# A change to a kernel

A Trainium2 kernel in Tile. Each change is traced through the code before it is run; then its result is given, and at the end why.

## The inputs

From the reference program:

~~~python
D_MODEL = 1024
BATCH = 1
SEQ = 256
DEPTH = 2
HEAD_DIM = 64
EPS = 1e-6
SWA_Q_HEADS = 8
SWA_KV_HEADS = 2
SWA_GROUP = SWA_Q_HEADS // SWA_KV_HEADS
WINDOW = 128
BLOCK = 128
SWA_WIDTH = SWA_Q_HEADS * HEAD_DIM
KV_WIDTH = SWA_KV_HEADS * HEAD_DIM
SSM_WIDTH = D_MODEL // 2
SSM_GROUP_CH = 16
SSM_GROUPS = SSM_WIDTH // SSM_GROUP_CH
SSM_STATE = 64
DT_MIN = 0.001
DT_MAX = 0.1
EVEN_IN = SWA_WIDTH + 2 * KV_WIDTH + SSM_WIDTH
EVEN_MIX = SWA_WIDTH + SSM_WIDTH
SB_HEADS = D_MODEL // HEAD_DIM
SB_WIDTH = SB_HEADS * HEAD_DIM
SB_BLOCK = 128
D_FF = -(-8 * D_MODEL // (3 * 256)) * 256
N_EVEN = (DEPTH + 1) // 2
N_ODD = DEPTH // 2
DEPTH_2 = 1
M_HEADS = 4
M_HEAD_DIM = 128
M_WIDTH = M_HEADS * M_HEAD_DIM
CONV_W = 4
CHUNK = 128
A_HEADS = 8
A_HEAD_DIM = 64
A_WIDTH = A_HEADS * A_HEAD_DIM
DIL_PATTERNS = ((128, 1), (512, 4), (2048, 16))
N_BUCKETS = 32
MAX_DISTANCE = 2048
MIX_WIDTH = M_WIDTH + A_WIDTH
IN_COLS = 3 * M_WIDTH + 2 * M_HEADS + 3 * A_WIDTH
PEER_HEADS = 8
def setup_inputs(seed=0):
    out = dict(first_inputs(seed))
    for name, value in second_inputs(seed + 1).items():
        if name != "x":
            out[name + "_2"] = value
    return out
def setup_inputs(seed=0):
    import zlib
    import numpy as np
    out = dict(_drawn_inputs(seed))
    spreads = {}
    factors = {'even_norm': 7.186,
     'q_norm': 8.0,
     'k_norm': 8.0,
     'sinks': 4.777,
     'ssm_a_re': 8.0,
     'ssm_b_re': 3.072,
     'ssm_b_im': 3.118,
     'ssm_c_re': 3.052,
     'ssm_c_im': 3.043,
     'ssm_b_glu': 8.0,
     'odd_norm': 4.078,
     'norm1_g_2': 4.67,
     'conv_b_2': 6.433,
     'ig_b_2': 200.0,
     'mh_norm_g_2': 8.0,
     'skip_m_2': 8.0,
     'qn_g_2': 8.0,
     'kn_g_2': 8.0,
     'norm2_g_2': 8.0,
     'w_query_2': 5.814,
     'sub_keys1_2': 5.986,
     'sub_keys2_2': 5.9,
     'expert_u_2': 6.449,
     'expert_v_2': 5.792}
    for name, (base, spread) in spreads.items():
        noise = np.random.default_rng([zlib.crc32(name.encode()), seed]).standard_normal(out[name].shape)
        drawn = base * np.exp(spread * noise) if base else spread * noise
        out[name] = __import__('jax').numpy.asarray(drawn.astype(out[name].dtype))
    for name, factor in factors.items():
        out[name] = (out[name] * factor).astype(out[name].dtype)
    return out
~~~

## The kernel

This version passes the check below. Parts that the changes do not touch are left out, as marked.

~~~python
import math
from contextlib import ExitStack
import numpy as np
import concourse.bass as bass
import concourse.tile as tile
from concourse import mybir
from concourse._compat import with_exitstack
F32 = mybir.dt.float32
F32R = mybir.dt.float32r
BF16 = mybir.dt.bfloat16
I32 = mybir.dt.int32
U32 = mybir.dt.uint32
AF = mybir.ActivationFunctionType
OP = mybir.AluOpType
AX = mybir.AxisListType
# ... lines 16 to 39 left out
NW = 232
# ... lines 41 to 45 left out
def tile_kernel(ctx: ExitStack, tc: tile.TileContext, x, w, eu, ev, pp, cst, rows, ifb, wif, bias, wqk, subk, out, stage=99, dbg=None):
    nc = tc.nc
    dbg = dbg or {}
    A = nc.scalar
    V = nc.vector
    G = nc.gpsimd
    T = nc.tensor
    S = nc.sync
    def act(o, i, f, **k):
        return A.activation(o, i, f, **k)
    def cp(o, i):
        return A.activation(o, i, AF.Copy)
    def tt(o, a, b, op, e=None):
        return (e or V).tensor_tensor(o, a, b, op=op)
    def mul(o, a, b, e=None):
        return tt(o, a, b, OP.mult, e)
    def add(o, a, b, e=None):
        return tt(o, a, b, OP.add, e)
    def sub(o, a, b, e=None):
        return tt(o, a, b, OP.subtract, e)
    def ts(o, a, s1, s2, op0, op1=None, e=None):
        if op1 is None:
            return (e or V).tensor_scalar(o, a, s1, None, op0=op0)
        return (e or V).tensor_scalar(o, a, s1, s2, op0=op0, op1=op1)
    def stt(o, a, s, b, op0, op1, **k):
        return V.scalar_tensor_tensor(o, a, s, b, op0=op0, op1=op1, **k)
    consts = ctx.enter_context(tc.tile_pool(name="consts", bufs=1))
    acts = ctx.enter_context(tc.tile_pool(name="acts", bufs=1))
    ring = ctx.enter_context(tc.tile_pool(name="ring", bufs=1))
    dram = ctx.enter_context(tc.tile_pool(name="dram", bufs=1, space=DRAM))
    psum = ctx.enter_context(tc.tile_pool(name="psum", bufs=1, space=PSUM))
    def bank(name="mm", bufs=4):
        return psum.tile([128, 512], F32, name=name, tag=name, bufs=bufs)
    class Stream:
        def __init__(self, ap, pool, nraw, tag, nh):
            self.ap, self.pool, self.nraw, self.tag, self.nh = ap, pool, nraw, tag, nh
            self.i = 0
            self.ahead = []
        def prefetch(self, into=None, e=None):
            self.ahead.append(self.load(into, e))
        def next(self):
            return self.ahead.pop(0) if self.ahead else self.load()
        def load(self, into=None, e=None):
            r = self.pool.tile([128, 1024], F32, name="raw", tag="raw", bufs=self.nraw)
            S.dma_start(r, self.ap[self.i])
            self.i += 1
            hi, lo = into or (ring.tile([128, 1024], F32R, name=n_, tag=n_, bufs=self.nh) for n_ in ("whi", "wlo"))
            cp(hi, r)
            self.last = sub(lo, r, hi.bitcast(F32), e)
            return hi, lo
    def split(hi, lo, src, eng_hi="a"):
        if eng_hi == "a":
            cp(hi, src)
        else:
            V.tensor_copy(hi, src)
        sub(lo, src, hi.bitcast(F32))
    xh = acts.tile([128, 8, 256], F32R, name="xh")
    xl = acts.tile([128, 8, 256], F32R, name="xl")
# ... lines 104 to 122 left out
    ident = C("ident")
# ... lines 124 to 126 left out
        (q or A).dma_start(t, bass.AP(tensor=rows.tensor, offset=rows.offset + a, ap=[[0, 128], [1, b - a]]))
        return t
    W = Stream(w, ring, 4, "w", 3)
# ... lines 130 to 137 left out
        V.tensor_copy(bfp(0), C("ident"))
        for n_, k_ in ((1, "mstrict"), (2, "mincl")):
# ... lines 140 to 155 left out
    def prep(gain, kind, acc=None, chunks=(), bufs=(), table=None, late=()):
# ... lines 157 to 176 left out
        def chunk_mm(j, hf, i):
            sl = slice(j * 128, (j + 1) * 128)
# ... lines 179 to 184 left out
        def xs(u):
            for j in range(2):
                sl = slice(j * 128, (j + 1) * 128)
# ... lines 188 to 286 left out
    def mm_ws(p, hi, lo, off, kn, rh, rl, stride=128):
        seq = ((hi, rh), (lo, rh), (hi, rl))
        for a, (l, r) in enumerate(seq):
            for k in range(kn):
                T.matmul(p, l[:, off + k * stride:off + k * stride + 128], r[:, k, :],
                         start=(a == 0 and k == 0), stop=(a == 2 and k == kn - 1))
    def mm_xs(p, xhi, xlo, hi, lo, first, last):
        T.matmul(p, xhi, hi, start=first, stop=False)
        T.matmul(p, xlo, hi, start=False, stop=False)
        T.matmul(p, xhi, lo, start=False, stop=last)
    def xs_block(n=512, tag="mm", hook=None, ps=None, es=()):
        per = 1024 // n
        for u in range(2 if ps else 0, 8 // per):
            ps = ps or [bank(tag), bank(tag)]
            hi, lo = W.next()
            if hook:
                W.prefetch(e=es[u] if es else None)
            for kk in range(per):
                k = u * per + kk
                for j in range(2):
                    sl = slice(j * 128, (j + 1) * 128)
# ... lines 308 to 316 left out
    def out_chunks(acc, os, first, last):
        ws = [W.next() for _ in os]
        for j in range(2):
            sl = slice(j * 128, (j + 1) * 128)
            for i, (oh, ol) in enumerate(os):
                hi, lo = ws[i]
# ... lines 323 to 328 left out
    def even_layer(_):
# ... lines 330 to 347 left out
        def exp_f32(o, x_):
            ni = st.tile([128, 16], I32, name="eni", tag="eni")
            nf, r_, q_ = (st.tile([128, 16], F32, name=n_, tag=n_) for n_ in ("enf", "er", "eq"))
# ... lines 351 to 385 left out
        def cmul(orr, oii, ar_, ai_, br_, bi_, shape, e=None):
            n_ = int(np.prod(shape[1:]))
# ... lines 388 to 413 left out
        lm1, den, wr, wi, t0, t1 = (t16(n) for n in ("lm1", "den", "wr", "wi", "t0", "t1"))
# ... lines 415 to 433 left out
        for m in (2, 3):
            hi, lo = W.next()
# ... lines 436 to 449 left out
        for d_ in range(LC):
# ... lines 451 to 521 left out
        with tc.manual_schedule(engines={mybir.EngineType.PE, mybir.EngineType.DVE, mybir.EngineType.Activation, mybir.EngineType.Pool}):
# ... lines 523 to 537 left out
    def even_core(sb, r, qp, kvp, ssq, kn_g, sk, bcd, cbd, clr, clr0, clr1, u4, uP, ec, es_, rho_t, dbt):
# ... lines 539 to 544 left out
        qT = sb.tile([128, 4, 256], F32, name="qT", tag="qT")
# ... lines 546 to 565 left out
        def heads_T(j):
            js = slice(j * 128, (j + 1) * 128)
# ... lines 568 to 573 left out
        def scores(j, b):
            n = 128 * (j + 1)
            js = slice(j * 128, (j + 1) * 128)
# ... lines 577 to 585 left out
        def smax(j, b):
            n, per, pb = 128 * (j + 1), 4 // (j + 1), at[j]["pb%d" % b]
            if b == 0:
                for k, w_ in (("mx", 8), ("nm", 8), ("e8", 8), ("den", 8)):
                    at[j][k] = sb.tile([128, w_], F32, name=k, tag=k + "8", bufs=2)
                at[j]["sc"] = sb.tile([128, 8, n], F32, name="sc", tag=("bcd0", "sc")[j])
# ... lines 592 to 597 left out
        def exps(j, b):
            n, per, pb = 128 * (j + 1), 4 // (j + 1), at[j]["pb%d" % b]
            for a_ in range(2):
                for i in range(per):
                    h = 2 * (per * b + i) + a_
                    act(at[j]["sc"][:, h, :n], pb[a_][:, i * n:(i + 1) * n], AF.Exp, bias=at[j]["nm"][:, h:h + 1],
                        accum_out=at[j]["den"][:, h:h + 1])
# ... lines 605 to 631 left out
        def out_split(j):
            js = slice(j * 128, (j + 1) * 128)
# ... lines 634 to 648 left out
        tk = [None]
        def taps():
            p = bank()
            for m in range(4):
                for i in range(2):
                    for q in range(4):
                        T.matmul(p[q * 32:(q + 1) * 32, m * 128:(m + 1) * 128],
                                 cbd[:, i, 4 * m + q].rearrange("p h q -> p (h q)"),
                                 bcd[i][:, 4 * m + q].rearrange("p j h q -> p (j h q)"), start=i == 0, stop=i == 1,
                                 skip_group_check=True)
            tk[0] = sb.tile([128, 4, 128], F32, name="tk", tag="bcd1")
# ... lines 660 to 665 left out
        def scan_ops(half):
# ... lines 667 to 670 left out
            if half == 0:
                g_ = [wk.tile([128, 2, 512], F32, name="g", tag="nxn", bufs=2) for _ in range(2)]
                g1, g2, g3, g4 = g_[0][:, 0], g_[0][:, 1], g_[1][:, 0], g_[1][:, 1]
                e = V
            else:
                g_ = sb.tile([128, 4, 512], F32, name="g", tag="cmG")
                g1, g2, g3, g4 = (g_[:, k] for k in range(4))
# ... lines 678 to 785 left out
        acc = out_accum()
# ... lines 787 to 805 left out
        for m in range(4):
            if m % 2 == 0:
                hi, lo = W.next()
# ... lines 809 to 821 left out
    def ffn(nxt, gain, kind, table=None):
        es = ExitStack()
        sb = es.enter_context(tc.tile_pool(name="ff", bufs=1))
        r, first = nxt
        pend = []
        def unit():
            hi, lo = W.next()
# ... lines 829 to 844 left out
        for f in range(1, 22):
            pg = unit()
# ... lines 847 to 855 left out
        bufs = [tuple(sb.tile([128, 1024], F32R, name="%s%d" % (n_, i)) for n_ in ("nwh", "nwl")) for i in range(2)]
# ... lines 857 to 859 left out
    def odd_layer(nxt):
        r, first = nxt
# ... lines 862 to 867 left out
        def proj():
            hi, lo = W.next()
# ... lines 870 to 877 left out
        def query(p):
            qT = sb.tile([128, 256], F32, name="oqT", tag="oqT", bufs=2)
# ... lines 880 to 904 left out
        def low(spl, sh):
            sl = sb.tile([128, 384], F32R, name="osl", tag="osl", bufs=4)
# ... lines 907 to 933 left out
        bufs = [tuple(sb.tile([128, 1024], F32R, name="%s%d" % (n_, i)) for n_ in ("nwh", "nwl")) for i in range(2)]
        with tc.manual_schedule(engines={mybir.EngineType.PE, mybir.EngineType.DVE, mybir.EngineType.Activation}):
# ... lines 936 to 943 left out
            qT = query(proj())
            for c in range(8):
# ... lines 946 to 955 left out
                sl = [low(*t) for t in zip(spl, sh)]
                if c < 7:
                    qp = proj()
                    qT = query(qp)
# ... lines 960 to 972 left out
    def mix2(nxt):
        r, first = nxt
        es = ExitStack()
        sb = es.enter_context(tc.tile_pool(name="m2", bufs=1))
        das = ExitStack()
        H8 = lambda t: t.rearrange("p (h d) -> p h d", d=64)
        H4 = lambda t: t.rearrange("p (h d) -> p h d", h=4)
        da = das.enter_context(tc.tile_pool(name="da", bufs=1))
        qn_g, kn_g = (row_b(n, da, S) for n in ("qn", "kn"))
        bias_t = da.tile([128, 8, 256], F32, name="bias_t")
        S.dma_start(bias_t, bias)
        lnm = load_c("lnm", da)
        G.tensor_tensor(bias_t, bias_t, lnm[:, None, :].to_broadcast([128, 8, 256]), op=OP.add)
        exp4, reset = load_c("exp4", sb, 4), load_c("reset", sb, 4)
        cvt = sb.tile([128, 20], F32, name="cvt")
        S.dma_start(cvt, pp[:, PP["cw"][0]:PP["cb"][1]])
        wqk_t = sb.tile([128, 8, 128], F32, name="wqk_t")
        S.dma_start(wqk_t, wqk)
        wif_r = sb.tile([128, 4, 129], F32, name="wif_r", tag="ht", bufs=2).rearrange("p a b -> p (a b)")[:, 0:288]
        S.dma_start(wif_r, wif)
        mh_g, sk_g = (row_b(n, sb, S) for n in ("mh", "skip"))
        ssq = da.tile([128, 2, 16], F32, name="ssq2")
        def squares(ps, o_):
            for j in range(2):
                sq = da.tile([128, 8, 64], F32, name="sq2", tag="sq2", bufs=2)
                act(sq, H8(ps[j]), AF.Square)
                V.tensor_reduce(ssq[:, j, o_:o_ + 8], sq, axis=AX.X, op=OP.add)
# ... lines 1000 to 1006 left out
        def heads(j):
            for which, ps in ((1, kp), (0, qp)):
                qn = da.tile([128, 8, 64], F32, name="qn2", tag="qn2%d" % which, bufs=1)
                mul(qn, H8(ps[j]), rq3[:, j, which * 8:which * 8 + 8, None].to_broadcast([128, 8, 64]))
# ... lines 1011 to 1013 left out
        def heads_T(j):
            for which, dst in ((0, aqT), (1, akT)):
                p = transpose4([at[j][which][:, 2 * i:2 * i + 2].rearrange("p a b -> p (a b)") for i in range(4)], "acc")
                cp(dst[:, :, j * 128:(j + 1) * 128], p.rearrange("p (c t) -> p c t", c=4))
        def scores(j, half):
            n = 128 * (j + 1)
            if half == 0:
                at[j]["sc"] = da.tile([128, 8, n], F32, name="asc%d" % j)
                at[j]["nm"] = da.tile([128, 8], F32, name="nm", tag="nm", bufs=2)
            sc, nm = at[j]["sc"], at[j]["nm"]
            hs = slice(4 * half, 4 * half + 4)
            for i in (2 * half, 2 * half + 1):
                for a in range(2):
                    p = bank("acc")
                    rr = slice(a * 64, (a + 1) * 64)
                    T.matmul(p[:, :n], aqT[rr, i, j * 128:(j + 1) * 128], akT[rr, i, :n], start=True, stop=True)
                    stt(sc[:, 2 * i + a], p[:, :n], 0.125, bias_t[:, 2 * i + a, 256 - n:], OP.mult, OP.add)
            V.tensor_reduce(nm[:, hs], sc[:, hs], axis=AX.X, op=OP.max, negate=True)
        def exps(j, half):
            sc, nm = at[j]["sc"], at[j]["nm"]
# ... lines 1034 to 1037 left out
            hs = slice(4 * half, 4 * half + 4)
            for h in range(4 * half, 4 * half + 4):
                act(sc[:, h], sc[:, h], AF.Exp, bias=nm[:, h:h + 1], accum_out=den[:, h:h + 1])
            V.reciprocal(rd[:, hs], den[:, hs])
        def scaled(j, half):
            for h in range(4 * half, 4 * half + 4):
                act(at[j]["sc"][:, h], at[j]["sc"][:, h], AF.Copy, scale=at[j]["rd"][:, h:h + 1])
        def probs_T(j, i):
            pt = wk.tile([128, 8, 128], F32, name="pt", tag="nxn", bufs=2)
            for q in range(2):
                p = transpose4([at[j]["sc"][:, 4 * q + k, i * 128:(i + 1) * 128] for k in range(4)], "acc")
                cp(pt[:, 4 * q:4 * q + 4], p.rearrange("p (h t) -> p h t", h=4))
            at[j]["pt%d" % i] = pt
        def values(j, i):
            if i == 0:
                at[j]["po"] = bank()
            for h in range(8):
                a = h % 2
                T.matmul(at[j]["po"][a * 64:(a + 1) * 64, h // 2 * 128:(h // 2 + 1) * 128], av[:, i, h, :],
                         at[j]["pt%d" % i][:, h], start=i == 0 and h < 2, stop=i == j, skip_group_check=True)
        aoh = sb.tile([128, 4, 256], F32R, name="aoh")
        aol = sb.tile([128, 4, 256], F32R, name="aol")
        def out_split(j):
            js = slice(j * 128, (j + 1) * 128)
            split(aoh[:, :, js], aol[:, :, js], at[j]["po"].rearrange("p (c t) -> p c t", c=4))
        cT = sb.tile([128, 4, 256], F32, name="cT")
        wih, wil = (sb.tile([128, 4, 128], F32R, name=n_, tag="D", bufs=2).rearrange("p a b -> p (a b)")[:, 0:288]
                    for n_ in ("wih", "wil"))
        split(wih, wil, wif_r)
        PE1 = (G, G, None, None)
        def conv_mm():
            hi, lo = W.next()
            W.prefetch()
            p = bank()
            mm_ws(p[:, :256], hi, lo, 0, 8, xh, xl)
            return p
        cy = {}
        def conv(m, p):
# ... lines 1076 to 1080 left out
            ts(y, u[:, 0:256], cw(0), None, OP.mult)
            for i in range(1, 4):
                stt(y, u[:, i:i + 256], cw(i), y, OP.mult, OP.add)
            cy[m] = y
        def silu(m):
            act(cT[:, m], cy.pop(m), AF.Silu, bias=cvt[:, 16 + m:17 + m])
# ... lines 1087 to 1091 left out
        def gates():
            p = bank()
            seq = ((wih, xh), (wih, xl), (wil, xh))
# ... lines 1095 to 1097 left out
            gp.append(p)
        gp = []
        def gates_ev():
            p = gp[0]
            mul(ig, p[0:4, 0:256], rb[0:4])
            ts(ig, ig, ifb_t[:, 0:1], None, OP.add)
            mul(fg, p[32:36, 0:256], rb[32:36])
            ts(fg, fg, ifb_t[:, 1:2], None, OP.add)
# ... lines 1106 to 1109 left out
        def gates_scan():
            stt(ls, fg, 0.0, ab, OP.min, OP.subtract)
            V.tensor_tensor_scan(bcum, reset, ls, 0.0, op0=OP.mult, op1=OP.add)
            sub(ra, ig, bcum)
            V.tensor_tensor_scan(rM[:, 0:128], one, ra[:, 0:128], 0.0, op0=OP.mult, op1=OP.max)
            add(m1, bcum[:, 127:128], rM[:, 127:128])
            V.tensor_tensor_scan(rM[:, 128:256], one, ra[:, 128:256], m1, op0=OP.mult, op1=OP.max)
            ts(negM, rM, -1.0, None, OP.mult)
# ... lines 1118 to 1122 left out
        def gates_col():
            p = bank("acc")
            for i, s_ in enumerate((ra[:, 0:128], ra[:, 128:256], em[:, 0:128], em[:, 128:256], iw, w0)):
                T.transpose(p[:, i * 4:(i + 1) * 4], s_, ident[:4, :4])
            V.tensor_copy(col, p[:, 0:24].rearrange("p (a h) -> p a h", a=6))
        qT = sb.tile([128, 4, 256], F32, name="mqT")
# ... lines 1129 to 1131 left out
        def qk(h):
            p = bank("acc")
            T.matmul(p[:, 0:256], wqk_t[:, h], cT[:, h], start=True, stop=True)
            T.matmul(p[:, 256:512], wqk_t[:, 4 + h], cT[:, h], start=True, stop=True)
            cp(qT[:, h], p[:, 0:256])
            act(kT[:, h], p[:, 256:512], AF.Copy, scale=ks)
        def k_chunk():
            p = bank("acc")
# ... lines 1140 to 1142 left out
            mul(k0, k0, col[:, 5, :, None].to_broadcast([128, 4, 128]))
# ... lines 1144 to 1151 left out
        def state():
            for hp in range(2):
                p = bank("acc")
# ... lines 1155 to 1157 left out
                cp(cst1[:, 2 * hp:2 * hp + 2], p[:, 0:258].rearrange("p (h d) -> p h d", h=2))
        def decay(c):
            t0 = slice(c * 128, (c + 1) * 128)
            p = bank("acc")
            for h in range(4):
                T.matmul(p[:, h * 128:(h + 1) * 128], exp4[:, h * 128:(h + 1) * 128], negM[:, t0], start=h == 0, stop=False,
                         skip_group_check=True)
                T.matmul(p[:, h * 128:(h + 1) * 128], bfp(0), bfp(2), start=False, stop=True, skip_group_check=True)
# ... lines 1166 to 1168 left out
            p = bank("acc")
            for h in range(4):
                T.matmul(p[:, h * 128:(h + 1) * 128], kT[:, h, t0], qT[:, h, t0], start=True, stop=True)
            mul(D, D, H4(p))
            ch[c]["D"] = D
        def chunk(c):
            t0 = slice(c * 128, (c + 1) * 128)
            D = ch[c]["D"]
            ht = sb.tile([128, 4, 129], F32, name="ht", tag="ht", bufs=2)
            for hp in range(2):
                p = bank("acc")
# ... lines 1180 to 1182 left out
                p3 = p[:, 0:258].rearrange("p (h d) -> p h d", h=2)
                if c == 0:
                    cp(ht[:, 2 * hp:2 * hp + 2], p3)
                else:
                    pi_ = bank("acc")
                    for a in range(2):
                        h = 2 * hp + a
                        T.matmul(pi_[:, a * 129:(a + 1) * 129], qT[:, h, t0], cst1[:, h], start=True, stop=True)
                    mul(ht[:, 2 * hp:2 * hp + 2], pi_[:, 0:258].rearrange("p (h d) -> p h d", h=2),
                        col[:, 4, 2 * hp:2 * hp + 2, None].to_broadcast([128, 2, 129]))
                    add(ht[:, 2 * hp:2 * hp + 2], ht[:, 2 * hp:2 * hp + 2], p3)
            ch[c]["ht"] = ht
        def chunk_norm(c):
# ... lines 1196 to 1198 left out
            for h in range(4):
                act(hsq[:, h], ht[:, h, 0:128], AF.Square, accum_out=hss[:, c, h:h + 1])
            tt(dn, dn, col[:, 2 + c], OP.max)
# ... lines 1202 to 1205 left out
        def head_norm():
            mul(hv, f2(hdn), f2(hdn), G)
            mul(hv, hv, f2(hss), G)
            ts(hv, hv, 1.0 / 128, EPS, OP.mult, OP.add, G)
# ... lines 1210 to 1223 left out
        def gated(c):
            hn = ch[c]["hn"]
            mul(hn, hn, sz[:, c])
            if "ym" in dbg:
                S.dma_start(dbg["ym"][c * 128:(c + 1) * 128, :], hn)
        def gated_T(c):
            hn = ch[c]["hn"]
            t0 = slice(c * 128, (c + 1) * 128)
            p = transpose4([hn[:, h * 128:(h + 1) * 128] for h in range(4)])
            split(yh_[:, :, t0], yl_[:, :, t0], p.rearrange("p (c t) -> p c t", c=4))
# ... lines 1234 to 1236 left out
        def hooks(*ps):
            it = iter(ps)
            return lambda: run(*next(it, ()))
        F = lambda f, *a: (lambda: f(*a))
        with tc.manual_schedule(engines={mybir.EngineType.PE, mybir.EngineType.DVE, mybir.EngineType.Activation}):
            V.memset(one, 1.0)
            V.memset(vE[:, :, :, 128:129], 1.0)
            qp = xs_block(512, "acc", hooks(), first)
            squares(qp, 0)
            rbs = []
            kp = xs_block(512, "acc", hooks((), (F(lambda: rbs.append(rows_of(r))),)))
# ... lines 1248 to 1257 left out
            p2 = conv_mm()
            silu(1)
            gates()
            heads_T(0)
            heads(1)
            conv(2, p2)
            p3 = conv_mm()
            silu(2)
            heads_T(1)
            conv(3, p3)
            ps = xs_block(512, "mm", hooks((F(silu, 3), F(A.preload_act_table_set, "natural_log_exp_and_others"), F(gates_ev), F(scores, 0, 0)),
# ... lines 1269 to 1273 left out
            ps = xs_block(512, "mm", hooks((F(qk, 0), F(qk, 1), F(gates_col), F(scaled, 0, 1)), (F(qk, 2), F(qk, 3), F(exps, 1, 0)),
# ... lines 1275 to 1278 left out
            ps = xs_block(512, "mm", hooks((F(state), F(decay, 1), F(scaled, 1, 1)), (F(chunk, 0), F(probs_T, 0, 0), F(chunk_norm, 0)),
# ... lines 1280 to 1283 left out
            das.close()
            sb = es.enter_context(tc.tile_pool(name="m2w", bufs=1))
            bufs = [tuple(sb.tile([128, 1024], F32R, name="%s%d" % (n_, i)) for n_ in ("nwh", "nwl")) for i in range(2)]
# ... lines 1287 to 1308 left out
        es.close()
        return nxt
    def finish_early():
        for j in range(2):
            S.dma_start(out[j * 128:(j + 1) * 128, :], xt[j])
    steps = [even_layer, lambda n: ffn(n, "odd_norm", "xs", "natural_log_exp_and_others"), odd_layer, lambda n: ffn(n, "norm1", "xs"), mix2]
    W_START = [0, 20, 86, 118, 184]
    only = dbg.get("only")
    V.memset(ones, 1.0)
    if only == 5:
        W.i = 216
        steps = []
    elif only is not None:
        W.i = W_START[only]
        nxt = None
        if only:
            nxt = prep(GAINS[only], "xs" if only in (2, 4) else "ws")
            late_consts()
        steps[only](nxt)
        finish_early()
        p1.close()
        return
    if only == 5:
        late_consts()
    nxt = None
    for i, f in enumerate(steps):
        nxt = f(nxt)
        if stage == i + 1:
            finish_early()
            p1.close()
            return
    if only == 5:
        nxt = prep("norm2", "ws")
    rc = consts.tile([128, 2], F32, name="rc")
    G.tensor_copy(rc, nxt[0])
    xd = dram.tile([256, 1024], F32, name="xd")
    for j in range(2):
        S.dma_start(xd[j * 128:(j + 1) * 128, :], xt[j])
# ... lines 1347 to 1372 stand in the diff
        else:
            hi, lo = W.next()
# ... lines 1375 to 1381 stand in the diff
        p = bank()
        for j in range(2):
            T.matmul(p[:, j * 128:(j + 1) * 128], qT[:, j * 128:(j + 1) * 128], subk_t[:, m], start=True, stop=True)
# ... lines 1385 to 1401 stand in the diff
                lambda: V.match_replace(s_, v_[:, 0:8], s_, -3.0e38),
                lambda: V.max(v_[:, 8:16], s_),
                lambda: V.max_index(i_[:, 8:16], v_[:, 8:16], s_)]
    def top_a(m):
        ops = [top16(tv[:, j, m], ti[:, j, m], scs[:, m * 256 + j * 128:m * 256 + (j + 1) * 128]) for j in range(2)]
# ... lines 1407 to 1416 stand in the diff
        cand = p2.tile([128, 16, 16], F32, name="cand", tag="cand", bufs=2)
        add(cand, v[:, 2 * h, :, None].to_broadcast([128, 16, 16]), v[:, 2 * h + 1, None, :].to_broadcast([128, 16, 16]), G)
        st_j[j]["cand", h] = cand
    def top_b2(j, hs):
        ops = [top16(st_j[j]["vc"][:, h], st_j[j]["ic"][:, h], st_j[j].pop(("cand", h)).rearrange("p a b -> p (a b)")) for h in hs]
# ... lines 1422 to 1428 stand in the diff
        V.tensor_reduce(gs, gt, axis=AX.X, op=OP.add)
# ... lines 1430 to 1436 stand in the diff
            if i == 0:
                V.tensor_scalar(q, ic, 4, None, op0=OP.logical_shift_right)
            else:
                V.tensor_scalar(q, ic, 15, None, op0=OP.bitwise_and)
            qf = p2.tile([128, 8, 16], F32, name="tqf", tag="tqf%d" % i, bufs=1)
            V.tensor_copy(qf, q)
            st_j[j]["qf"].append(qf)
    def top_d0(j, i, h):
        d_ = st_j[j]
        oh = p2.tile([128, 16, 16], F32, name="toh", tag="cand", bufs=2)
        tt(oh, d_["qf"][i][:, h, :, None].to_broadcast([128, 16, 16]), iota[:, None, 0:16].to_broadcast([128, 16, 16]), OP.is_equal)
        mul(oh, oh, d_["iF"][:, 2 * h + i, None, :].to_broadcast([128, 16, 16]), G)
        d_["oh", i, h] = oh
    def top_d1(j, i, h):
        V.tensor_reduce(st_j[j]["e12"][:, i, h], st_j[j].pop(("oh", i, h)), axis=AX.X, op=OP.add)
    def top_e0(j):
# ... lines 1453 to 1517 stand in the diff
        credit[0] += slack
        while bg and credit[0] >= bg[0][0]:
            c_, f_ = bg.pop(0)
            credit[0] -= c_
            f_()
# ... lines 1523 to 1540 stand in the diff
                qs.append(q_step(m + 3))
            if m == 1:
                rows_of(rc, (one_p, dg_p, rb_p))
# ... lines 1544 to 1558 stand in the diff
            bg.append((0.2, lambda j=j: top_b0(j)))
            bg.append((0.0, lambda j=j: (top_b1(j, 0), top_b1(j, 1))))
            for h in range(0, 8, 2):
                bg.append((0.0, lambda j=j, h=h: bg.__setitem__(slice(0, 0), top_b2(j, (h, h + 1))
                                                                + ([(0.0, lambda: (top_b1(j, h + 2), top_b1(j, h + 3)))] if h < 6 else []))))
            bg.append((1.0, lambda j=j: top_c(j)))
            ih = [(i, h) for i in range(2) for h in range(8)]
            bg.append((0.35, lambda j=j: top_d0(j, 0, 0)))
            for n_, x_ in enumerate(ih):
                if n_ < 15:
# ... lines 1569 to 1621 stand in the diff
    return (Wm.reshape(K // (128 * per), per, 128, N // n, n).transpose(3, 0, 2, 1, 4).reshape(-1, 128, 1024))
def _ws(Wm):
    K, M = Wm.shape
    return Wm.reshape(K // 128, 128, M // 128, 128).transpose(2, 1, 0, 3).reshape(M // 128, 128, K)
def _rows(Wm):
    return Wm.reshape(-1, 128, 1024)
def _bucket(d):
    n = np.maximum(d, 1).astype(np.float32)
    large = 16 + (np.log(n / np.float32(16)) / np.float32(np.log(2048 / 16)) * np.float32(16)).astype(np.int32)
    return np.where(d < 16, np.maximum(d, 0), np.minimum(large, 31))
def _consts():
    c = np.zeros((128, NCC), np.float32)
    def put(n, v):
        c[:v.shape[0], CC[n][0]:CC[n][1]] = v
    i, j = np.arange(128)[:, None], np.arange(128)[None, :]
    s = np.arange(256)[None, :]
    d = 128 + i - s
    put("ident", np.eye(128, dtype=np.float32))
    put("swa", np.where((d >= 0) & (d < 128), 0.0, NEG))
    mult = ((d >= 0) & (d <= 128)).astype(np.float64) + ((d >= 0) & (d % 4 == 0)) + ((d >= 0) & (d % 16 == 0))
    put("lnm", np.log(np.maximum(mult, 1)))
    put("negtri", np.where(i >= j, -1.0, 0.0))
    put("mstrict", np.where(i < j, 0.0, NEG))
    put("mincl", np.where(i <= j, 0.0, NEG))
    put("hmask", (i // 16 % 2 == np.arange(2)[None, :]).astype(np.float32))
    put("negone", np.full((128, 128), -1.0))
    put("iota", np.broadcast_to(j, (128, 128)))
    e4 = np.zeros((4, 4, 128), np.float32)
    for h in range(4):
        e4[h, h] = 1
    put("exp4", e4.reshape(4, 512))
    r = np.ones((4, 256), np.float32)
# ... lines 1654 to 1656 left out
def pack(I):
    I = {k: np.asarray(v) for k, v in I.items()}
# ... lines 1659 to 1666 left out
    def ffn(L):
        a, b, c = _ws(I["ffn_w_gate"][L]), _ws(I["ffn_w_up"][L]), _rows(I["ffn_w_down"][L])
        u = []
        for f in range(22):
            u += [a[f], b[f]]
            if 1 <= f < 19:
                u.append(c[f - 1])
# ... lines 1674 to 1690 left out
    assert w.shape == (NW, 128, 1024), w.shape
    eu = np.ascontiguousarray(g("expert_u_2").reshape(128, 128, 8, 128).transpose(0, 3, 2, 1)).reshape(128, 128, 1024)
    ev = np.ascontiguousarray(g("expert_v_2").reshape(128, 128, 1024))
# ... lines 1694 to 1711 left out
    assert rows.shape == (NRR,)
# ... lines 1713 to 1722 left out
    subk = np.stack([g("sub_keys1_2"), g("sub_keys2_2")], 1).reshape(16, 128, 128).transpose(2, 0, 1)
    d_ = dict(x=I["x"][0], w=w, eu=eu, ev=ev, pp=pp, cst=_consts(), rows=rows, ifb=ifb, wif=wif, bias=bias, wqk=wqk, subk=subk)
    return {k: np.ascontiguousarray(v) for k, v in d_.items()}
ORDER = ["x", "w", "eu", "ev", "pp", "cst", "rows", "ifb", "wif", "bias", "wqk", "subk"]
def kernel(**inputs):
# ... lines 1728 to 1732 left out
    for name in ORDER:
        a = packed[name]
        arrays[f"in_{name}_dram"] = a
        args.append(nc.dram_tensor(f"in_{name}_dram", a.shape, mybir.dt.from_np(a.dtype), kind="ExternalInput").ap())
# ... lines 1737 to 1741 left out
~~~

## The check

Each version is built for the chip and then run in the instruction-level simulator with its race detector on. The run must end, and the outputs must be finite and agree with the reference within bounds. A version can fail by a data race, a semaphore race, a deadlock, NaN or inf, wrong values, a read of memory that it has not written, or a refusal by the build. The simulator fills memory that was never written with NaN and refuses most reads of bytes that still belong to an earlier tile. Tile gives a tile its slot at its first write; tiles of one tag take their slots in the order in which the code first writes them, while other ready work may be reordered; a deadlock over slots is found when the kernel is built.

## Change 1, to the kernel above

~~~diff
--- before.py
+++ after.py
@@ -1347,26 +1347,40 @@
     p1.close()
     p2 = ctx.enter_context(tc.tile_pool(name="p2", bufs=1))
     iota = C("iota")
-    NB = 2
-    EB = 128 // NB
-    GS = [None] * NB
-    GS[0] = p2.tile([128, EB, 256], F32, name="gs0", tag="gs0")
-    g1 = ExitStack()
-    p3 = g1.enter_context(tc.tile_pool(name="p3", bufs=1))
-    scs = p3.tile([128, 4096], F32, name="scs")
-    nh, nl = (p3.tile([128, 8, 256], F32R, name=n_) for n_ in ("nh", "nl"))
-    one_p = p3.tile([128, 128], F32, name="one_p")
-    dg_p = p3.tile([128, 2, 128], F32, name="dg_p")
-    rb_p = p3.tile([128, 256], F32, name="rb_p")
-    nf = [p3.tile([128, 256], F32, name="nf%d" % i) for i in range(3)]
+    GS = p2.tile([128, 128, 256], F32, name="gs")
+    scs = GS[:, 112:128].rearrange("p e t -> p (e t)")
+    subk_t = GS[:, 104:112].rearrange("p e t -> p (e t)").rearrange("p (m k) -> p m k", m=16)
+    S.dma_start(subk_t, subk)
+    one_p = p2.tile([128, 128], F32, name="one_p")
+    dg_p = p2.tile([128, 2, 128], F32, name="dg_p")
+    rb_p = p2.tile([128, 256], F32, name="rb_p")
     G.memset(one_p, 1.0)
-    subk_t = p3.tile([128, 16, 128], F32, name="subk_t")
-    S.dma_start(subk_t, subk)
-    pkT = p2.tile([128, 5, 256], BF16, name="pkT")
-    iota4 = p2.tile([128, 128, 4], BF16, name="iota4")
-    V.tensor_copy(iota4, iota[:, :, None].to_broadcast([128, 128, 4]))
-    tv = p2.tile([128, 2, 16, 16], F32, name="tv", tag="gb", bufs=2)
-    ti = p2.tile([128, 2, 16, 16], U32, name="ti", tag="gb", bufs=2)
+    pidx = p2.tile([128, 256], U32, name="pidx")
+    pe1 = p2.tile([128, 256], F32, name="pe1")
+    pg = p2.tile([128, 256], F32, name="pg")
+    e2b = p2.tile([128, 2, 128], BF16, name="e2b")
+    idb = p2.tile([128, 128], BF16, name="idb")
+    V.tensor_copy(idb, ident)
+    pcol = p2.tile([128, 1], F32, name="pcol")
+    eye = p2.tile([128, 32, 32], BF16, name="eye")
+    G.memset(eye, 0.0)
+    G.memset(eye.rearrange("p a b -> p (a b)")[:, 0:1024:33], 1.0)
+    tk = GS[:, 96:104].rearrange("p e t -> p (e t)")
+    tk_at = [0]
+    def tk_tile(n, *shape, dt=F32):
+        t = tk[:, tk_at[0]:tk_at[0] + n]
+        tk_at[0] += n
+        if dt is not F32:
+            t = t.bitcast(dt)
+        names = "abcd"[:len(shape)]
+        return t.rearrange("p (%s) -> p %s" % (" ".join(names), " ".join(names)), **dict(zip(names, shape)))
+    tv = tk_tile(512, 2, 16, 16)
+    ti = tk_tile(512, 2, 16, 16, dt=U32)
+    tiF, tvc, tic = tk_tile(256, 16, 16), tk_tile(128, 8, 16), tk_tile(128, 8, 16, dt=U32)
+    tgt, te12 = tk_tile(128, 8, 16), tk_tile(256, 2, 8, 16)
+    jk = p2.tile([128, 128], F32, name="jk")
+    mul(jk, ident, iota)
+    V.tensor_reduce(pcol, jk, axis=AX.X, op=OP.add)
     def q_step(m):
         if m < 2:
             p = nxt[1][m]
@@ -1375,7 +1389,7 @@
             ahead()
             p = bank()
             mm_ws(p[:, :256], hi, lo, 0, 8, xh, xl)
-        qT = p3.tile([128, 256], F32, name="pqT", tag="pqT", bufs=5)
+        qT = GS[:, 90 + m % 5]
         cp(qT, p[:, :256])
         return qT
     def s_step(m, qT):
@@ -1385,17 +1399,6 @@
         sc = scs[:, m * 256:(m + 1) * 256].rearrange("p (j k) -> p j k", j=2)
         for j in range(2):
             act(sc[:, j], p[:, j * 128:(j + 1) * 128], AF.Copy, scale=rc[:, j:j + 1])
-        if "s" in dbg:
-            for j in range(2):
-                S.dma_start(dbg["s"][j * 128:(j + 1) * 128, m], sc[:, j])
-    def norm_a(k):
-        f = nf[k % 3]
-        add(f, xh[:, k].bitcast(F32), xl[:, k].bitcast(F32))
-        mul(f, f, rb_p)
-    def norm_b(k):
-        cp(nh[:, k], nf[k % 3])
-    def norm_c(k):
-        sub(nl[:, k], nf[k % 3], nh[:, k].bitcast(F32))
     def top16(v_, i_, s_):
         return [lambda: V.max(v_[:, 0:8], s_),
                 lambda: V.max_index(i_[:, 0:8], v_[:, 0:8], s_),
@@ -1407,10 +1410,8 @@
         bg.extend((0.21, f) for pair in zip(*ops) for f in pair)
     st_j = {}
     def top_b0(j):
-        iF = p2.tile([128, 16, 16], F32, name="tiF", tag="tiF", bufs=1)
+        iF, vc, ic = tiF, tvc, tic
         V.tensor_copy(iF, ti[:, j])
-        vc = p2.tile([128, 8, 16], F32, name="tvc", tag="tvc", bufs=1)
-        ic = p2.tile([128, 8, 16], U32, name="tic", tag="tic", bufs=1)
         st_j[j] = dict(iF=iF, vc=vc, ic=ic)
     def top_b1(j, h):
         v = tv[:, j]
@@ -1422,7 +1423,7 @@
         return [(0.34, f) for pair in zip(*ops) for f in pair]
     def top_c(j):
         vc, ic = st_j[j]["vc"], st_j[j]["ic"]
-        gt = p2.tile([128, 8, 16], F32, name="gt", tag="gt", bufs=1)
+        gt = tgt
         sub(gt, vc, vc[:, :, 0:1].to_broadcast([128, 8, 16]))
         act(gt, gt, AF.Exp)
         gs = p2.tile([128, 8], F32, name="gsum", tag="gsum", bufs=1)
@@ -1430,7 +1431,7 @@
         V.reciprocal(gs, gs)
         mul(gt, gt, gs[:, :, None].to_broadcast([128, 8, 16]))
         st_j[j]["gt"] = gt
-        st_j[j]["e12"] = p2.tile([128, 2, 8, 16], F32, name="e12", tag="e12", bufs=1)
+        st_j[j]["e12"] = te12
         st_j[j]["qf"] = []
         for i in range(2):
             q = p2.tile([128, 8, 16], U32, name="tq", tag="tq", bufs=1)
@@ -1453,65 +1454,84 @@
         d_ = st_j[j]
         d_["p"] = p = bank("acc", 4)
         f = lambda t: t.rearrange("p h k -> p (h k)")
+        V.tensor_copy(e2b[:, j], f(d_["e12"][:, 1]))
         for i, s_ in enumerate((f(d_["e12"][:, 0]), f(d_["e12"][:, 1]), f(d_["gt"]))):
             T.transpose(p[:, i * 128:(i + 1) * 128], s_, ident)
     def top_e1(j):
         p = st_j[j]["p"]
         js = slice(j * 128, (j + 1) * 128)
-        V.tensor_copy(pkT[:, 0:2, js], p[:, 0:256].rearrange("p (a t) -> p a t", a=2))
-        r = p2.tile([128, 2, 128], F32, name="gres")
-        V.tensor_copy(pkT[:, 2, js], p[:, 256:384])
-        sub(r[:, 0], p[:, 256:384], pkT[:, 2, js])
-        V.tensor_copy(pkT[:, 3, js], r[:, 0])
-        sub(r[:, 1], r[:, 0], pkT[:, 3, js])
-        V.tensor_copy(pkT[:, 4, js], r[:, 1])
+        V.tensor_copy(pe1[:, js], p[:, 0:128])
+        stt(pidx[:, js], pe1[:, js], 128.0, p[:, 128:256], OP.mult, OP.add)
+        V.tensor_copy(pg[:, js], p[:, 256:384])
     def u_step(e):
         hi, lo = UW.next()
         ahead()
         p = bank()
-        mm_ws(p[:, :256], hi, lo, 0, 8, *((nh, nl) if e < EB else (xh, xl)))
-        act(GS[e // EB][:, e % EB], p[:, :256], AF.Gelu)
-    def gate_a(t0, b):
-        a = p2.tile([128, 3, 2, EB, 4], BF16, name="ga", tag="ga", bufs=2)
-        o = p2.tile([128, 2, 128, 4], BF16, name="gb", tag="gb", bufs=2)
-        def tb(i, n):
-            return pkT[:, i, t0:t0 + 8].rearrange("p (g t) -> p g t", g=2)[:, :, None, :].to_broadcast([128, 2, n, 4])
-        def ib(c, n):
-            return iota4[:, c:c + n, :][:, None].to_broadcast([128, 2, n, 4])
-        tt(a[:, 2], ib(b * EB, EB), tb(0, EB), OP.is_equal)
-        tt(o, ib(0, 128), tb(1, 128), OP.is_equal)
-        for i in range(3):
-            mul(a[:, i], a[:, 2], tb(2 + i, EB))
-        return a, o
-    def gate_mm(a, o, pool):
-        p = bank(*pool)
-        for i in range(8):
-            for k in range(3):
-                T.matmul(p[:, i * EB:(i + 1) * EB], o[:, i // 4, :, i % 4], a[:, k, i // 4, :, i % 4], start=k == 0, stop=k == 2)
-        return p
-    def gate_mul(t0, b, p):
-        g = GS[b][:, :, t0:t0 + 8]
-        mul(g, g, p[:, 0:8 * EB].rearrange("p (t e) -> p e t", t=8))
-    class Gates:
-        def __init__(self, b, pool):
-            self.b, self.pool, self.n, self.made, self.a, self.p = b, pool, 0, 0, [], []
-        def prime(self):
-            if self.made < 32:
-                self.a.append(gate_a(8 * self.made, self.b))
-                self.made += 1
-        def weigh(self):
-            n, p = self.p.pop(0)
-            gate_mul(8 * n, self.b, p)
-        def step(self, more=True):
-            self.p.append((self.n, gate_mm(*self.a.pop(0), self.pool)))
-            self.n += 1
-            if more:
-                self.prime()
-            while len(self.p) > (1 if self.n < 32 else 0):
-                self.weigh()
-        def until(self, share):
-            while self.n < min(32, math.ceil(32 * share)):
-                self.step()
+        mm_ws(p[:, :256], hi, lo, 0, 8, xh, xl)
+        cp(GS[:, e], p[:, :256])
+    NS = 64
+    slots = []
+    evr = ev.rearrange("a b d -> (a b) d")
+    tok = lambda s, g: 128 * (s // 32) + 32 * g + s % 32
+    toks = lambda t, s: t[:, 128 * (s // 32) + s % 32:128 * (s // 32) + s % 32 + 97:32]
+    kinds = ["raw"] * 4 + ["whi"] * 3 + ["wlo"] * 3 + ["xh"] * 2 + ["xl"] * 2
+    n_slot = [0]
+    half_ = [None]
+    def slot():
+        k = kinds[n_slot[0] % len(kinds)]
+        first = n_slot[0] % 2 == 0
+        n_slot[0] += 1
+        if k in ("xh", "xl"):
+            if first:
+                half_[0] = acts.tile([128, 2, 1024], F32, name="vx", tag=k)
+            return half_[0][:, 0 if first else 1]
+        return ring.tile([128, 1024], F32, name="vt", tag=k, bufs=4 if k == "raw" else 3)
+    def gather(s):
+        out_ = []
+        for g in range(4):
+            v = slot()
+            G.indirect_dma_start(v, None, evr, bass.IndirectOffsetOnAxis(ap=pidx[:, tok(s, g):tok(s, g) + 1], axis=0))
+            out_.append(v)
+        return out_
+    xs_ = {}
+    def spread(s):
+        p = bank()
+        for g in range(4):
+            c = tok(s, g) % 128
+            T.matmul(p[:, g * 128:(g + 1) * 128], idb[:, c:c + 1].to_broadcast([128, 128]), e2b[:, s // 32],
+                     start=g == 0, stop=True, skip_group_check=True)
+        o = p2.tile([128, 512], F32, name="o2", tag="o2", bufs=3)
+        ts(o, p, pcol[:, 0:1], None, OP.is_equal)
+        xs_[s] = o
+    def extract(s):
+        o = xs_.pop(s)
+        p = bank()
+        for g in range(4):
+            T.matmul(p[:, g * 128:(g + 1) * 128], o[:, g * 128:(g + 1) * 128], GS[:, :, tok(s, g)],
+                     start=g == 0, stop=True, skip_group_check=True)
+        pk = p2.tile([128, 4], F32, name="pk", tag="pk", bufs=2)
+        for g in range(4):
+            t = tok(s, g)
+            stt(jk, iota, pe1[:, t:t + 1], p[:, g * 128:(g + 1) * 128], OP.is_equal, OP.mult, accum_out=pk[:, g:g + 1])
+        mul(pk, pk, toks(rb_p, s))
+        act(pk, pk, AF.Gelu)
+        mul(pk, pk, toks(pg, s))
+        w32 = p2.tile([128, 4, 32], F32, name="w32", tag="w32", bufs=3)
+        mul(w32, pk[:, :, None].to_broadcast([128, 4, 32]), eye[:, s % 32, None, :].to_broadcast([128, 4, 32]))
+        return w32
+    def apply(s, vs, w32):
+        j, i = s // 32, s % 32
+        for hf in range(2):
+            for g in range(4):
+                T.matmul(acc[j][hf][32 * g:32 * g + 32], w32[:, g], vs[g][:, hf * 512:(hf + 1) * 512],
+                         start=i == 0, stop=i == 31, skip_group_check=True)
+    def store(j):
+        for hf in range(2):
+            c = slice(hf * 512, (hf + 1) * 512)
+            xr = p2.tile([128, 512], F32, name="xr", tag="o2", bufs=3)
+            S.dma_start(xr, xd[j * 128:(j + 1) * 128, c])
+            add(xr, xr, acc[j][hf])
+            S.dma_start(out[j * 128:(j + 1) * 128, c], xr)
     bg = []
     credit = [0.0]
     def run_bg(slack):
@@ -1523,18 +1543,12 @@
         if not bg:
             credit[0] = 0.0
     UW = Stream(eu, ring, 4, "u", 3)
-    VW = Stream(ev, ring, 4, "u", 3)
     def ahead():
-        for st_, n_ in ((W, NW), (UW, 128), (VW, 128)):
+        for st_, n_ in ((W, NW), (UW, 128)):
             if st_.i < n_:
                 st_.prefetch()
                 return
-    vh = [None, None]
-    def v_split(e):
-        if e == 0:
-            vh[:] = [acts.tile([128, 8, 256], F32R, name=n_, tag=t_) for n_, t_ in (("vh", "xh"), ("vl", "xl"))]
-        split(vh[0][:, e % 8], vh[1][:, e % 8], GS[e // EB][:, e % EB])
-    with tc.manual_schedule(engines={mybir.EngineType.PE, mybir.EngineType.DVE, mybir.EngineType.Activation}):
+    with tc.manual_schedule(engines={mybir.EngineType.PE, mybir.EngineType.DVE, mybir.EngineType.Activation, mybir.EngineType.Pool}):
         qs = [q_step(m) for m in range(3)]
         for m in range(16):
             if m < 13:
@@ -1544,15 +1558,8 @@
             s_step(m, qs.pop(0))
             if m:
                 top_a(m - 1)
-            for k, f_ in ((m - 5, norm_c), (m - 4, norm_b), (m - 3, norm_a)):
-                if 0 <= k < 8:
-                    f_(k)
-            run_bg(0.8)
+            run_bg(1.2)
         top_a(15)
-        for k in range(8):
-            G.tensor_copy(xh[:, k], nh[:, k])
-            G.tensor_copy(xl[:, k], nl[:, k])
-        gates = [Gates(0, ("acc", 4)), Gates(1, ("mm", 4))]
         u = [0]
         due = []
         for j in range(2):
@@ -1569,53 +1576,30 @@
                     bg.append((0.35, lambda j=j, y_=ih[n_ + 1]: top_d0(j, *y_)))
                 bg.append((0.35, lambda j=j, x_=x_: top_d1(j, *x_)))
             bg.append((0.0, lambda j=j: due.extend([(u[0] + 2, top_e0, j), (u[0] + 4, top_e1, j)])))
-        lead = EB + 14
         for e in range(128):
             u[0] = e
-            if e == EB:
-                g1.close()
-                p4 = ctx.enter_context(tc.tile_pool(name="p4", bufs=1))
-                GS[1] = p4.tile([128, EB, 256], F32, name="gs1")
             u_step(e)
             if due and due[0][0] == e:
                 _, f_, j = due.pop(0)
                 f_(j)
-            if e < lead - 5:
+            if e < 120:
                 run_bg(1.15)
-            elif e == lead - 5:
-                run_bg(1e9)
-            elif e == lead:
-                gates[0].prime()
-            elif e > lead:
-                gates[0].until((e - lead) / (124 - lead))
-            if e in (125, 126):
-                gates[1].prime()
         acc = out_accum()
-        v_split(0)
-        gates[1].step(False)
-        v_split(1)
-        gates[1].step(False)
-        for e in range(128):
-            hi, lo = VW.next()
-            ahead()
-            if e < 126:
-                v_split(e + 2)
-            ah, al = vh[0][:, e % 8], vh[1][:, e % 8]
-            for j in range(2):
-                sl = slice(j * 128, (j + 1) * 128)
-                for hf in range(2):
-                    c = slice(hf * 512, (hf + 1) * 512)
-                    mm_xs(acc[j][hf], ah[:, sl], al[:, sl], hi[:, c], lo[:, c], e == 0, e == 127)
-            if e in (1, 2):
-                gates[1].prime()
-            gates[1].until((e + 1) / 60)
-    for j in range(2):
-        xr = ring.tile([128, 1024], F32, name="xr", tag="raw", bufs=4)
-        S.dma_start(xr, xd[j * 128:(j + 1) * 128, :])
-        for hf in range(2):
-            c = slice(hf * 512, (hf + 1) * 512)
-            add(xr[:, c], xr[:, c], acc[j][hf])
-            S.dma_start(out[j * 128:(j + 1) * 128, c], xr[:, c])
+        vs = [gather(s) for s in range(3)]
+        spread(0)
+        spread(1)
+        ws_ = [extract(0)]
+        for s in range(NS):
+            if s + 2 < NS:
+                spread(s + 2)
+            if s + 1 < NS:
+                ws_.append(extract(s + 1))
+            apply(s, vs.pop(0), ws_.pop(0))
+            if s + 3 < NS:
+                vs.append(gather(s + 3))
+            if s == 31:
+                store(0)
+        store(1)
 def _xs(Wm, n=512):
     K, N = Wm.shape
     per = 1024 // n
~~~

### Trace

1. Hunks, in order.
   - Setup: pool `p3` and the two 64 KiB halves go. One tile `GS` [128,128,256] F32 (128 KiB) also hosts `scs` (planes 112-127), `subk_t` (104-111) and `tk` (96-103). New tiles are `pidx`, `pe1`, `pg`, `e2b`, `idb`, `pcol`, `eye`, `jk`.
   - `q_step`: `qT = GS[:, 90 + m % 5]`.
   - `s_step`/norm: the debug store and `norm_a/b/c` are removed.
   - `top_*`: temporaries become views of `tk`.
   - `top_e0/e1`: `pkT` is replaced by `e2b`, `pe1`, `pidx`, `pg`.
   - `u_step`: plain copy into `GS[:, e]`. Gates are replaced by `slot`, `gather`, `spread`, `extract`, `apply`, `store`.
   - Loops: Pool joins the manual order, `run_bg(1.2)`, and a 64-step loop.

2. Space. Beside 131072 bytes, new `p2` holds one_p 512, dg_p, rb_p, pidx, pe1, pg 5x1024, e2b 512, idb 256, eye 2048, jk 512, cand 2048, tq 512, tqf 1024, o2 6144, w32 1536, and about 130 of small tiles: roughly 20.4 KB. The old phase two held pkT 2560, iota4 1024, gb 4096, ga 6144, cand 2048 and the rest, roughly 22.0 KB beside the same 131072. The new peak is smaller.

3. Are the views inside `GS` overwritten too early? `u_step(e)` writes plane e, so `tk` must be dead before e=96, `scs` before e=112. Cost of `top_a`: 2x5 ops x 0.21 = 2.1 per m, 33.6 in all. The m loop pays 15x1.2 = 18, leaving 15.6. Per j: 0.2 + 4x3.4 + 1.0 + 16x0.35 + 16x0.35 = 26.0, so 52 for both. Then 67.6/1.15 is about 59 iterations. `due.extend([(u[0] + 2, top_e0, j), (u[0] + 4, top_e1, j)])` fires near 61 and 63, well before 96. The qT planes 90-94 are finished in the m loop: m+5 reuses a plane, while `qs` runs three ahead.

4. `tk` size: 512+512+256+128+128+128+256 = 1920 of 2048. `tiF`, `tgt`, `te12` are shared by j=0 and j=1. Can j=1 spoil j=0 before `top_e0(0)`? That comes two iterations after j=0's last `top_d1`; j=1 needs at least 13.8/1.15 = 12 iterations before `top_c(1)` writes `tgt`, and later still for `te12`. Nothing is lost.

5. Index arithmetic. `eu` is packed as [e1, p, k, e2], so `mm_ws` gives rows e2 and `GS[e2, e1, t]`. `stt(pidx[:, js], pe1[:, js], 128.0, p[:, 128:256], OP.mult, OP.add)` gives 128*e1+e2, at most 16383, exact in fp32, with one PSUM input only (`pe1` is in SBUF). `evr` has 16384 rows in the same order. The transposes put slots on partitions, so `pidx[:, t:t+1]` is one row number per slot.

6. `spread(0)`: weights are column c of `idb` broadcast; the product is `e2b[c, n]` on every partition. Integers up to 127 are exact in BF16. `pcol` is the row sum of ident*iota, so partition number. `ts(o, p, pcol, ..., is_equal)` is the one-hot [e2, slot]. All `e2b` bytes are written by `top_e0` for j=0,1 before the call. With `start=g == 0` the first write clears the bank's bits and the other three write disjoint columns; per the Trainium skill's PSUM page, they then overwrite clear bits.

7. `extract`: one-hot times `GS[:, :, t]` gives [slot, e1]; the `stt` with `iota == pe1` and accumulation picks one element. Does any NaN plane meet a zero weight? All 128 planes are written by `u_step`, including those that hosted views. The score then takes `toks(rb_p, s)`, four columns; for s=63 these are 159, 191, 223, 255, inside 256. The old path multiplied the features by `rb_p` first; a per-token scale commutes with the product, and Gelu now follows it. `xh` is no longer overwritten by the normalised copy, so every plane is consistently unscaled.

8. `apply`: the w32 column is nonzero only at s%32, since `[0:1024:33]` names 0,33,...,1023. Output partition 32g + s%32 of `acc[j]` is `tok(s, g)`. Start at i=0 clears bank x quadrant only, for M=32 at 32g; later i accumulate zeros on the other rows. The group for j=0 ends at s=31, j=1 begins at 32 in other banks.

9. Slots. Fourteen per cycle; `gather(s+3)` takes n=4s+12..4s+15, reusing n-14 = 4s-2..4s+1. For the paired `vx` tile the second half of the previous occupant is n-13, at most 4s+1 for the first-half allocation n=4s+14. All belong to steps up to s, whose `apply(s)` precedes the gather. The first cycle: gathers 0-2 take raw, whi, wlo and xh, last used by `u_step(127)`. Parity: 10 and 12 are even, and 14 is even, so `first` stays right.

10. Tag `o2`, bufs 3, at s=31: o32 is extracted, o33 waits, xr0 and xr1 are allocated, then o34. Does `spread(34)`, which precedes `extract(33)`, lock up? The PE matmul of `spread(34)` goes to its own bank and `extract(33)` follows on PE without needing o34; xr0 is also freed by its add and store. No cycle. w32 has two live of three; mm banks suffice.

11. Pool in manual order: `cand` has two buffers, with `top_b1` pairs consumed by `top_b2` before the next pair, and `top_d0` one ahead of `top_d1`. Vector and Pool wait on each other only in code order. The offset column read by the gather is written by Vector at about e=63, long before. `rows_of` and `out_accum` bodies are left out; their calls keep their arguments.

12. Legality: Pool touches no PSUM operand in the new lines; stationary broadcasts with step 0 lie within the skill's stated column-step range for fast weight load. Accumulation on the `stt` form is not shown in the printed lines elsewhere, yet the helper forwards `**k`; this stays a small doubt.

13. Weighing: no fault was followed to a failure. The riskiest access is the `tk`/`scs` overlay in `GS`, closed by the credit count ending near e=63 before plane 96. The forecast is a pass, with residual doubt on the builder's acceptance of the broadcast weights and the indirect gather.

Verdict before the run: it passes the check (chance of passing: 75 in 100).

### Result

The version passed the check. It also gave the right result on a Trainium2 chip.

## Why change 1 passed

A near version was refused by the build:

~~~text
ValueError: Not enough space for pool "p2" with 162.375 kb per partition, max_allocated=0 in MemoryType.SB. There was 150.4375 kb per partition left
  Pool allocated at kernel.py:1348
  line 1714, in kernel: tile_kernel(tc, *args, o)
~~~

From that version to this one:

~~~diff
--- before.py
+++ after.py
@@ -1366,6 +1366,17 @@
     G.memset(eye, 0.0)
     G.memset(eye.rearrange("p a b -> p (a b)")[:, 0:1024:33], 1.0)
-    tv = p2.tile([128, 2, 16, 16], F32, name="tv")
-    ti = p2.tile([128, 2, 16, 16], U32, name="ti")
+    tk = GS[:, 96:104].rearrange("p e t -> p (e t)")
+    tk_at = [0]
+    def tk_tile(n, *shape, dt=F32):
+        t = tk[:, tk_at[0]:tk_at[0] + n]
+        tk_at[0] += n
+        if dt is not F32:
+            t = t.bitcast(dt)
+        names = "abcd"[:len(shape)]
+        return t.rearrange("p (%s) -> p %s" % (" ".join(names), " ".join(names)), **dict(zip(names, shape)))
+    tv = tk_tile(512, 2, 16, 16)
+    ti = tk_tile(512, 2, 16, 16, dt=U32)
+    tiF, tvc, tic = tk_tile(256, 16, 16), tk_tile(128, 8, 16), tk_tile(128, 8, 16, dt=U32)
+    tgt, te12 = tk_tile(128, 8, 16), tk_tile(256, 2, 8, 16)
     jk = p2.tile([128, 128], F32, name="jk")
     mul(jk, ident, iota)
@@ -1379,5 +1390,5 @@
             p = bank()
             mm_ws(p[:, :256], hi, lo, 0, 8, xh, xl)
-        qT = p2.tile([128, 256], F32, name="pqT", tag="pqT", bufs=5)
+        qT = GS[:, 90 + m % 5]
         cp(qT, p[:, :256])
         return qT
@@ -1400,8 +1411,6 @@
     st_j = {}
     def top_b0(j):
-        iF = p2.tile([128, 16, 16], F32, name="tiF", tag="tiF", bufs=1)
+        iF, vc, ic = tiF, tvc, tic
         V.tensor_copy(iF, ti[:, j])
-        vc = p2.tile([128, 8, 16], F32, name="tvc", tag="tvc", bufs=1)
-        ic = p2.tile([128, 8, 16], U32, name="tic", tag="tic", bufs=1)
         st_j[j] = dict(iF=iF, vc=vc, ic=ic)
     def top_b1(j, h):
@@ -1415,5 +1424,5 @@
     def top_c(j):
         vc, ic = st_j[j]["vc"], st_j[j]["ic"]
-        gt = p2.tile([128, 8, 16], F32, name="gt", tag="gt", bufs=1)
+        gt = tgt
         sub(gt, vc, vc[:, :, 0:1].to_broadcast([128, 8, 16]))
         act(gt, gt, AF.Exp)
@@ -1423,5 +1432,5 @@
         mul(gt, gt, gs[:, :, None].to_broadcast([128, 8, 16]))
         st_j[j]["gt"] = gt
-        st_j[j]["e12"] = p2.tile([128, 2, 8, 16], F32, name="e12", tag="e12", bufs=1)
+        st_j[j]["e12"] = te12
         st_j[j]["qf"] = []
         for i in range(2):
@@ -1492,5 +1501,5 @@
             T.matmul(p[:, g * 128:(g + 1) * 128], idb[:, c:c + 1].to_broadcast([128, 128]), e2b[:, s // 32],
                      start=g == 0, stop=True, skip_group_check=True)
-        o = p2.tile([128, 512], F32, name="o2", tag="o2", bufs=2)
+        o = p2.tile([128, 512], F32, name="o2", tag="o2", bufs=3)
         ts(o, p, pcol[:, 0:1], None, OP.is_equal)
         xs_[s] = o
@@ -1518,10 +1527,10 @@
                          start=i == 0, stop=i == 31, skip_group_check=True)
     def store(j):
-        xr = p2.tile([128, 1024], F32, name="xr", tag="xr", bufs=1)
-        S.dma_start(xr, xd[j * 128:(j + 1) * 128, :])
         for hf in range(2):
             c = slice(hf * 512, (hf + 1) * 512)
-            add(xr[:, c], xr[:, c], acc[j][hf])
-            S.dma_start(out[j * 128:(j + 1) * 128, c], xr[:, c])
+            xr = p2.tile([128, 512], F32, name="xr", tag="o2", bufs=3)
+            S.dma_start(xr, xd[j * 128:(j + 1) * 128, c])
+            add(xr, xr, acc[j][hf])
+            S.dma_start(out[j * 128:(j + 1) * 128, c], xr)
     bg = []
     credit = [0.0]
~~~

Space was the easiest thing to break. The message states the rule: pool "p2" needed 162.375 kb per partition and 150.4375 was left, so the near version was 11.9375 too big.

The differing lines remove 16.5 KiB: `tv` and `ti` 4, five `pqT` buffers 5, `tiF`, `tvc`, `tic` 2, `gt` and `e12` 1.5, and `xr` 4. The third `o2` buffer returns 2. The net is 14.5, giving 147.875 against 150.4375, provided the room left is unchanged.

The price is that the small tiles now lie in planes of `GS` that `u_step` fills later. From the code, `tk` is planes 96 to 103, `subk_t` 104 to 111, `scs` 112 to 127, and qT uses planes 90 to 94. `qT = GS[:, 90 + m % 5]` is safe because only about three are ahead and the m loop ends before `u_step(0)`. For `tk`, the charges total 33.6 + 52, less 18 paid in the m loop; 67.6/1.15 is about 59 calls, and the `top_e0` that `due.extend` queues reads the last views two iterations later, at about e=60. That is well before e=96. `xr` sharing tag `o2` with `bufs=3` also leaves no cycle.

The trace in hindsight. Steps 2 and 3 decided it. Step 2's list recounts to 20224 bytes; its "about 130 of small tiles" brings 20352, or 19.875 KiB, which with 128 KiB is the 147.875 derived from the message. Step 3's 33.6, 18, 26.0 and 59 all hold. Steps 9 and 10, on slots and `o2`, recount as written.



The build and the chip run settle the doubt of step 12 on `accum_out` in `stt` and of step 13 on the broadcast weights and the indirect gather. Step 11 rested on the left-out bodies of `rows_of` and `out_accum`.

To carry over. When small tiles are moved into parts of a large tile that is filled later, add up the pool's bytes against the room left, and count at which iteration the last view is read against the iteration that overwrites its plane.
